# A change to a kernel

A Trainium2 kernel in raw Bass. Each change is traced through the code before it is run; then its result is given, and at the end why.

## The inputs

From the reference program:

~~~python
D_MODEL = 1024
BATCH = 1
SEQ = 512
DEPTH = 1
H_A = 8
DQK_A = D_MODEL // 16
DV_A = D_MODEL // 8
QK_A = H_A * DQK_A
V_A = H_A * DV_A
CHUNK = 64
CONV_K = 4
H_B = 8
HD_B = D_MODEL // 8
W_B = H_B * HD_B
QBLK = 128
D_FF = 4 * D_MODEL
EPS = 1e-6
IN_SIZES = (QK_A, QK_A, V_A, V_A, H_A, H_A, W_B, W_B, W_B, D_MODEL, D_MODEL)
IN_COLS = sum(IN_SIZES)
MLA_HEADS = 8
MLA_Q_RANK = 256
MLA_KV_RANK = 128
MLA_NOPE_DIM = 64
MLA_ROPE_DIM = 32
MLA_QK_DIM = MLA_NOPE_DIM + MLA_ROPE_DIM
MLA_V_DIM = 64
MLA_WIDTH = MLA_HEADS * MLA_V_DIM
DSA_HEADS = 8
DSA_KV_HEADS = 2
DSA_HEAD_DIM = 64
DSA_WIDTH = DSA_HEADS * DSA_HEAD_DIM
DSA_ROT_DIM = DSA_HEAD_DIM // 4
IDX_HEADS = 8
IDX_DIM = 32
IDX_ROT_DIM = IDX_DIM // 4
INDEX_TOPK_MAX = 256
ROPE_THETA = 500000.0
Q_BLOCK = 128
NORM_EPS = 1e-6
D_IN = sum(IN_SPLITS)
_drawn_inputs = setup_inputs
def setup_inputs(seed=0):
    out = dict(first_inputs(seed))
    for name, value in second_inputs(seed + 1).items():
        if name != "x":
            out[name + "_2"] = value
    return out
def setup_inputs(seed=0):
    import zlib
    import numpy as np
    out = dict(_drawn_inputs(seed))
    spreads = {}
    factors = {'b_gate': 8.0,
     'sb_q_norm_g': 3.314,
     'sb_k_norm_g': 3.095,
     'norm_gain_2': 8.0,
     'b_merge_2': 41.744,
     'mla_q_norm_2': 8.0,
     'mla_kv_norm_2': 8.0,
     'mla_q_gain_2': 8.0,
     'mla_k_gain_2': 8.0,
     'dsa_q_gain_2': 8.0,
     'dsa_k_gain_2': 8.0}
    for name, (base, spread) in spreads.items():
        noise = np.random.default_rng([zlib.crc32(name.encode()), seed]).standard_normal(out[name].shape)
        drawn = base * np.exp(spread * noise) if base else spread * noise
        out[name] = __import__('jax').numpy.asarray(drawn.astype(out[name].dtype))
    for name, factor in factors.items():
        out[name] = (out[name] * factor).astype(out[name].dtype)
    return out
~~~

## The kernel

This version passes the check below. Parts that the changes do not touch are left out, as marked.

~~~python
from contextlib import ExitStack
import numpy as np
import concourse.bass as bass
from concourse import mybir
F32 = mybir.dt.float32
F32R = mybir.dt.float32r
ALU = mybir.AluOpType
ACT = mybir.ActivationFunctionType
AX = mybir.AxisListType
P = 128
SEQ = 512
TB = SEQ // P
DM = 1024
KT = DM // P
HEADS = 8
FF = 4096
CHUNKS = FF // DM
EPS = 1e-6
# ... lines 19 to 30 left out
TRI = {0: 0, 1: 512, 3: 896, 2: 1024}
TRI_COLS = 1280
QK_M = 96
NOPE = 64
D_D = 64
# ... lines 36 to 60 left out
def program(nc, x_in, wall, gains, head_par, sb_gains, b_if, *rest):
    *block2_in, out = rest
    with ExitStack() as ctx:
        def sb(name, shape, dt=F32):
            return ctx.enter_context(nc.sbuf_tensor(name, shape, dt))
# ... lines 66 to 69 left out
        S = Signals()
        w_raw = sb("w_raw", [P, 2, 4, 512])
        w_hi = sb("w_hi", [P, 2, KT, 512], F32R)
        w_lo = sb("w_lo", [P, 2, KT, 512], F32R)
        h_hi = sb("h_hi", [P, KT, SEQ], F32R)
        h_lo = sb("h_lo", [P, KT, SEQ], F32R)
        ident = sb("ident", [P, P])
        mean = sb("mean", [P, P])
        ones = sb("ones", [P, P])
        ones_r = sb("ones_r", [P, P], F32R)
        eps = sb("eps", [P, 1])
        gain = sb("gain", [P, 3 * KT])
        ss = sb("ss", [P, 3, TB])
        lnv = sb("lnv", [P, 3, TB])
        rstd = sb("rstd", [P, 3, TB])
        K = 1024
        base = (nc.sbuf_base + 31) // 32 * 32
        slab = sb("slab", [P, 90 * 256])
        def at(name, offset, shape, dt=F32):
            return nc.alloc_sbuf_tensor_at(name, shape, dt, offset=base + int(offset))
        y_hi = at("y_hi", 0, [P, KT, SEQ], F32R)
        y_lo = at("y_lo", 16 * K, [P, KT, SEQ], F32R)
        sp_hi = at("sp_hi", 32 * K, [P, TRI_COLS], F32R)
        sp_lo = at("sp_lo", 37 * K, [P, TRI_COLS], F32R)
# ... lines 94 to 105 stand in the diff
        par = sb("par", [P, 7])
# ... lines 107 to 112 stand in the diff
        act_hi = at("act_hi", 0, [P, KT, SEQ], F32R)
        act_lo = at("act_lo", 16 * K, [P, KT, SEQ], F32R)
        relu = at("relu", 32 * K, [P, 2, SEQ])
        relu_sq = at("relu_sq", 36 * K, [P, 2, SEQ])
        (g_i, g_f, g_abs, g_ls, g_F, g_a, g_G, g_m, one_row) = [
            at(f"gate_row{i}", (16 + 2 * i) * K, [HEADS, SEQ]) for i in range(9)]
        g_out = at("g_out", 40 * K, [HEADS, 2, SEQ])
        bif = sb("bif", [HEADS, 2])
        (positions, inv_freq, wide_gains, c_gains, b_merge) = block2_in
        cosine = sb("cosine", [P, TB, N_FREQ])
        sine = sb("sine", [P, TB, N_FREQ])
        c_gain = sb("c_gain", [P, 3])
        merge_bias = sb("merge_bias", [P, 2 * KT])
        c_ss = sb("c_ss", [P, 21, HEADS])
        w_idx = sb("w_idx", [P, TB, HEADS])
        top8 = sb("top8", [P, 3, 8])
        tick = sb("tick", [P, 33])
        mx = sb("mx", [P, 2, TB])
        row_sum = sb("row_sum", [P, 2, TB])
# ... lines 132 to 161 left out
        gain_qa, gain_ka, gain_qb, gain_kb = [at(f"gain_w{i}", (88 * 1024 + 384 * i), [P, d])
                                              for i, d in enumerate((96, 96, 64, 64))]
# ... lines 164 to 169 left out
        x2_d = nc.dram_tensor("x2", [SEQ, DM], F32, kind="Internal").ap()
        gates_d = nc.dram_tensor("gates", [3 * KT, P, SEQ], F32, kind="Internal").ap()
        o_d = nc.dram_tensor("heads_out", [KT, P, SEQ], F32, kind="Internal").ap()
        def bcast(ap, shape):
            return ap.broadcast_to(shape)
# ... lines 175 to 186 left out
            PIECES.append((q_b3[:, t:t + 1], 1, HEADS, D_D))
        P_KB, P_A, P_QB = 8, 9, 17
        LOW = {3: 0, 2: 512, 0: 896, 1: 1024}
        TOPB = {1: 1024, 2: 512, 3: 0}
# ... lines 191 to 197 stand in the diff
        def load_half(g, half, first=False):
            if not first:
                nc.sync.wait_ge(S["w_lo_done"], 2 * g + half - 1)
            nc.sync.dma_start(w_raw[:, half], wall[bass.ds(g, 1), :, 4 * half:4 * half + 4, :]
                              .rearrange("a p k n -> p (a k) n")).then_inc(S[f"w_landed{half}"], 16)
        def split_hi(g, slot, half, first=False, used=None):
# ... lines 204 to 206 left out
            nc.scalar.activation(w_hi[:, slot, 4 * half:4 * half + 4, :], w_raw[:, half], ACT.Copy)\
# ... lines 208 to 214 left out
        def project(g, slot, n, bank, j, tokens=False, act=None, kts=KT, k0=0, first=False, ready=None,
# ... lines 216 to 220 left out
            for k in range(kts):
# ... lines 222 to 229 left out
                for q, (w, a) in enumerate(((w_hi, a_hi), (w_hi, a_lo), (w_lo, a_hi))):
# ... lines 231 to 234 left out
                    mm = nc.tensor.matmul(proj[:, bank, :], lhsT, rhs, start=(k == 0 and q == 0),
                                          stop=(k == kts - 1 and q == 2))
            return mm
        def made(mm):
            mm.then_inc(S["tile_made"], 1)
# ... lines 240 to 243 left out
        def norm_rstd(r, t):
# ... lines 245 to 250 left out
            nc.scalar.activation(rstd[:, r, t:t + 1], lnv[:, r, t:t + 1], ACT.Exp, scale=-0.5).then_inc(S["norm_rstd"], 1)
# ... lines 252 to 259 left out
        def norm_lo(r, k):
            nc.vector.wait_ge(S["norm_hi"], KT * r + k + 1)
            nc.vector.scalar_tensor_tensor(h_lo[:, k], norm_bank(k), gain[:, KT * r + k:KT * r + k + 1],
                                           h_hi[:, k], ALU.mult, ALU.subtract).then_inc(S["norm_lo"], 1)
        def norm_pe(r, tiles_before):
            if tiles_before:
                nc.tensor.wait_ge(S["tile_free"], tiles_before)
            for t in range(TB):
                nc.tensor.wait_ge(S["norm_scaled"], TB * r + t + 1)
                for k in range(KT):
                    mm = nc.tensor.transpose(norm_bank(k)[:, t * P:(t + 1) * P], xs[:, t, k * P:(k + 1) * P], ident[:, :])
                    if t == TB - 1:
                        mm.then_inc(S["norm_turned"], 1)
        pos_b = pos_f[:, :, None].broadcast_to([P, TB, N_FREQ])
        freq_b = freqs[:, None, :].broadcast_to([P, TB, N_FREQ])
        A3, T3, C3 = ang[:, :, :], turns[:, :, :], angles_c[:, :, :]
        ANGLES = [
            (pos_f, lambda v: v.tensor_copy(pos_f[:, :], pos_i[:, :])),
            (ang, lambda v: v.tensor_tensor(A3, pos_b, freq_b, ALU.mult)),
            (turns, lambda v: v.tensor_scalar(T3, A3, 1 / (2 * PI), ROUND, ALU.mult, ALU.add)),
            (turns, lambda v: v.tensor_scalar(T3, T3, ROUND, None, ALU.subtract)),
            (ang, lambda v: v.scalar_tensor_tensor(A3, T3, -TWO_PI_HI, A3, ALU.mult, ALU.add)),
            (ang, lambda v: v.scalar_tensor_tensor(A3, T3, -TWO_PI_LO, A3, ALU.mult, ALU.add)),
            (angles_c, lambda v: v.tensor_scalar(C3, A3, PI / 2, None, ALU.add)),
            (turns, lambda v: v.tensor_scalar(T3, C3, PI, 2 * PI, ALU.is_gt, ALU.mult)),
# ... lines 285 to 303 left out
        def _(pool):
            gp = nc.gpsimd
            for dst, src in ((gain, gains), (hp, head_par), (sbg, sb_gains), (bif, b_if), (c_gain, c_gains), (merge_bias, b_merge),
                             (pos_i, positions), (freqs, inv_freq.broadcast_to([P, N_FREQ]))):
                gp.dma_start(dst[:], src).then_inc(S["par_landed"], 16)
            gp.memset(ident[:, :], 0.0).then_inc(S["c0"], 1)
# ... lines 310 to 315 stand in the diff
                             pattern=[[-1, P]], channel_multiplier=1).then_inc(S["consts"], 1)
            gp.tensor_copy(ones_r[:, :], ones[:, :]).then_inc(S["consts"], 1)
            gp.affine_select(out=tri[:, :], in_=ones[:, :], compare_op=ALU.is_ge, fill=0.0, base=0,
                             pattern=[[-1, P]], channel_multiplier=1).then_inc(S["consts"], 1)
# ... lines 320 to 331 stand in the diff
                for i in range(TB):
                    d = sp[:, TRI[i]:TRI[i] + P]
                    gp.affine_select(out=d, in_=d, compare_op=ALU.is_gt, fill=0.0, base=0,
                                     pattern=[[1, P]], channel_multiplier=-1).then_inc(S["sp_masked"], 1)
                gp.wait_ge(S["p_done"], h + 1)
                for i in range(TB):
                    d = decay[:, TRI[i]:TRI[i] + P]
# ... lines 339 to 341 left out
                for i in range(TB):
                    d = z[:, TRI[i]:TRI[i] + P]
# ... lines 344 to 351 left out
            for i, dst in enumerate((gain_qa, gain_ka, gain_qb, gain_kb)):
                d = dst.shape[1]
                gp.dma_start(dst[:, :], wide_gains[i:i + 1, 0:d].broadcast_to([P, d])).then_inc(S["wide_landed"], 16)
# ... lines 355 to 358 left out
            for t in range(TB):
                gp.wait_ge(S["c_scaled"], P_A + 2 * t + 2)
                gp.tensor_tensor(k_a3[:, t:t + 1], k_a3[:, t:t + 1],
                                 gain_ka[:, None, None, :].broadcast_to([P, 1, HEADS, QK_M]), ALU.mult)\
                    .then_inc(S["ka_gained"], 1)
            for kind, (q, k, v, d) in enumerate(((q_a2, k_a2, v_a2, QK_M), (q_b2, k_b2, v_b2, D_D))):
                for c in range(4):
                    B = 4 * kind + c
# ... lines 367 to 408 left out
                    if B == 6:
                        gp.wait_ge(S["o_landed"], 32)
                        for i in range(4):
                            gp.tensor_tensor(o_all[:, i], o_all[:, i], g_all[:, i], ALU.mult).then_inc(S["o_times_g"], 1)
# ... lines 413 to 426 left out
        def _(act):
            a = nc.scalar
            x_tiles = x_in.rearrange("(t p) d -> p t d", p=P)
            for t in range(TB):
                a.dma_start(x_res[:, t], x_tiles[:, t]).then_inc(S[f"x_first{t}"], 16)
# ... lines 432 to 438 stand in the diff
            for hf in (0, 1):
                split_hi(0, 0, hf, first=True)
            for u in range(2):
                a.activation(mx[:, u, 0:1], eps[:, :], ACT.Copy).then_inc(S[f"o_sb{u}"], 1)
# ... lines 443 to 452 left out
            a.activation(g_abs[:, :], g_f[:, :], ACT.Abs).then_inc(S["rows_act"], 1)
            a.wait_ge(S["rows_act"], 1)
            a.activation(g_abs[:, :], g_abs[:, :], ACT.Exp, scale=-1.0).then_inc(S["rows_act"], 1)
            a.wait_ge(S["rows_act"], 2)
            a.activation(g_abs[:, :], g_abs[:, :], ACT.Ln, bias=1.0).then_inc(S["rows_act"], 1)
# ... lines 458 to 462 left out
            a.activation(g_out[:, 1, :], g_m[:, :], ACT.Exp, scale=-1.0).then_inc(S["rows_act"], 1)
            a.wait_ge(S["rows_stored"], 16)
            with a.Fori(0, HEADS) as h:
# ... lines 466 to 469 left out
                for j, (raw, sq) in enumerate(((q_b, sq_q), (k_b, sq_k))):
                    a.wait_ge(S["tile_made"], n + j + 1)
                    a.wait_ge(S["head_done"], h + 1)
                    a.activation(raw[:, :], proj[:, j], ACT.Copy)
                    a.activation(sq[:, :], proj[:, j], ACT.Square).then_inc(S["tile_free"], 1)
# ... lines 475 to 477 left out
                a.activation(qk_pad[:, 3:3 + SEQ], proj[:, 0], ACT.Copy).then_inc(S["tile_free"], 1)
                for j, sq in enumerate((sq_q, sq_k)):
                    a.wait_ge(S["ssq_made"], 2 * h + j + 1)
                    a.activation(sq[:, :], pa[:, 512 * j:512 * (j + 1)], ACT.Ln, bias=eps[:, 0:1]).then_inc(S["rms_ln"], 1)
                    a.wait_ge(S["rms_ln"], 2 * h + j + 1)
                    a.activation(sq[:, :], sq[:, :], ACT.Exp, scale=-0.5).then_inc(S["rms_b"], 1)
                a.wait_ge(S["tile_made"], n + 4)
                a.activation(v_bT[:, :], proj[:, 1], ACT.Copy).then_inc(S["tile_free"], 1)
                split_hi(ga + 2, 1, 0)
                a.wait_ge(S["z_made"], h + 1)
                a.activation(z[:, :], pa[:, 0:TRI_COLS], ACT.Copy, scale=HD_B ** -0.5).then_inc(S["z_sb"], 1)
                a.wait_ge(S["z_sb"], h + 1)
                a.wait_ge(S["conv"], 4 * h + 4)
                a.activation(sp[:, :], z[:, :], ACT.Abs).then_inc(S["sp_act"], 1)
                a.wait_ge(S["sp_act"], 3 * h + 1)
                a.activation(sp[:, :], sp[:, :], ACT.Exp, scale=-1.0).then_inc(S["sp_act"], 1)
                a.wait_ge(S["sp_act"], 3 * h + 2)
                a.activation(sp[:, :], sp[:, :], ACT.Ln, bias=1.0).then_inc(S["sp_act"], 1)
                a.wait_ge(S["tile_made"], n + 5)
                a.activation(v_aT[:, :], proj[:, 0], ACT.Copy).then_inc(S["tile_free"], 1)
                a.activation(silu[:, :], conv[:, :], ACT.Sigmoid).then_inc(S["silu_sig"], 1)
# ... lines 499 to 505 stand in the diff
                a.wait_ge(S["arg_a"], 4 * h + 4)
                a.activation(decay[:, :], decay[:, :], ACT.Exp).then_inc(S["decay_exp"], 1)
                a.wait_ge(S["tile_made"], n + 7)
                a.activation(gate_a[:, :], proj[:, 0], ACT.Copy).then_inc(S["tile_free"], 1)
# ... lines 510 to 521 stand in the diff
                a.wait_ge(S["tile_made"], n + 8)
                a.activation(gate_b[:, :], proj[:, 1], ACT.Sigmoid, bias=par[:, 6:7]).then_inc(S["tile_free"], 1)
            a.preload_act_table_set("natural_log_exp_and_others")
            for g in range(G_OUT, G_MLP):
# ... lines 526 to 532 left out
            with a.Fori(0, CHUNKS) as c:
                g = G_MLP + 4 * c
                n = T_MLP + 16 * c
                for gg in range(2):
                    split_hi(g + gg + 1, gg % 2, 0)
                    for j in range(4):
# ... lines 539 to 546 left out
                        a.activation(act_hi[:, i], relu[:, i % 2], ACT.Square).then_inc(S["a_hi_done"], 1)
# ... lines 548 to 558 left out
            def evac(n, dst, src=None, wait=None):
                a.wait_ge(S["tile_made"], n + 1)
                a.activation(dst, proj[:, n % 2, 0:512] if src is None else src, ACT.Copy).then_inc(S["tile_free"], 1)
            def split(g):
                for hf in (0, 1):
                    split_hi(g, g % 2, hf)
            def square(p):
# ... lines 566 to 569 left out
                a.activation(o.rearrange("p (t h d) -> p t h d", t=T, h=h), x, ACT.Square).then_inc(S["c_squared"], 1)
            def root(p):
# ... lines 572 to 574 left out
                a.activation(r, r, ACT.Ln, bias=eps[:, 0:1], scale=1.0 / d).then_inc(S["c_ln"], 1)
                a.wait_ge(S["c_ln"], p + 1)
                a.activation(r, r, ACT.Exp, scale=-0.5).then_inc(S["c_root"], 1)
# ... lines 578 to 589 left out
            for m in range(3):
                a.wait_ge(S["c_turned"], m + 1)
                dst = cq_hi[:, m] if m < 2 else ckv_hi[:, 0]
                a.activation(dst, pa[:, 512 * m:512 * (m + 1)], ACT.Copy, scale=c_gain[:, m:m + 1]).then_inc(S["c_hi"], 1)
# ... lines 594 to 600 left out
            for t in range(TB):
# ... lines 602 to 604 left out
                a.activation(q_a2[:, t, 512:768], proj[:, 1, 0:256], ACT.Copy).then_inc(S["tile_free"], 1)
# ... lines 606 to 641 left out
            def head_turns(u, B, d):
                X = (pa, pm)[u]
# ... lines 644 to 652 left out
            def head_pT(u, B):
                X = (pa, pm)[u]
                a.wait_ge(S[f"p_turned{u}"], B + 1)
                a.activation(pT[u][:, :], X[:, 0:TRI_COLS], ACT.Copy).then_inc(S[f"pT_sb{u}"], 1)
            def head_out(u, B):
                X = (pa, pm)[u]
# ... lines 659 to 662 left out
            def gate(c, s, i):
# ... lines 664 to 667 left out
                a.activation(gate_st[:, q], proj[:, q], ACT.Copy).then_inc(S["tile_free"], 1)
# ... lines 669 to 671 left out
            for kind, d in enumerate((QK_M, D_D)):
                with a.Fori(0, 2) as b:
                    for s in range(2):
# ... lines 675 to 691 left out
                        a.dma_start(o_d[bass.ds(B, 1)].rearrange("a p n -> p (a n)"), o_st[:, :]).then_inc(S["o_stored"], 16)
            a.wait_ge(S["tile_free"], T_BR)
            def gated(kind, steps):
                for i in steps:
                    if i < 4:
                        a.wait_ge(S["o_times_g"], 4 * kind + i + 1)
                        a.activation(g_all[:, 4 * kind + i], g_all[:, 4 * kind + i], ACT.Sigmoid).then_inc(S["g_sig"], 1)
                    if i >= 1:
                        a.wait_ge(S["o_gated"], 4 * kind + i)
                        a.activation(h_hi[:, 4 * kind + i - 1], o_all[:, 4 * kind + i - 1], ACT.Copy).then_inc(S["oh_hi"], 1)
# ... lines 702 to 714 left out
            for j in range(KT):
                a.wait_ge(S["merged"], j + 1)
                a.activation(mg_hi[:, j], m_all[:, KT + j], ACT.Copy).then_inc(S["mg_hi"], 1)
# ... lines 718 to 720 left out
        def _(dve):
# ... lines 722 to 735 left out
            for i, (dst, op) in enumerate(ANGLES):
# ... lines 737 to 739 left out
            v.wait_ge(S["rows_act"], 3)
            v.scalar_tensor_tensor(g_ls[:, :], g_f[:, :], 0.0, g_abs[:, :], ALU.min, ALU.subtract).then_inc(S["rows_dve"], 1)
            v.wait_ge(S["rows_dve"], 1)
            v.tensor_tensor_scan(g_F[:, :], one_row[:, :], g_ls[:, :], 0.0, ALU.mult, ALU.add).then_inc(S["rows_dve"], 1)
            v.wait_ge(S["rows_dve"], 2)
            v.tensor_tensor(g_a[:, :], g_i[:, :], g_F[:, :], ALU.subtract).then_inc(S["rows_a"], 1)
            v.wait_ge(S["rows_a"], 1)
            v.tensor_tensor_scan(g_G[:, :], g_a[:, :], g_a[:, :], 0.0, ALU.max, ALU.max).then_inc(S["rows_dve"], 1)
            v.wait_ge(S["rows_dve"], 3)
            v.tensor_tensor(g_m[:, :], g_F[:, :], g_G[:, :], ALU.add).then_inc(S["rows_m"], 1)
# ... lines 750 to 762 stand in the diff
                for j, (raw, r) in enumerate(((q_b, sq_q), (k_b, sq_k))):
# ... lines 764 to 770 stand in the diff
                for j in range(1, 4):
                    v.wait_ge(S["conv"], 4 * h + j)
                    v.scalar_tensor_tensor(conv[:, :], qk_pad[:, j:j + SEQ], par[:, j:j + 1], conv[:, :],
                                           ALU.mult, ALU.add).then_inc(S["conv"], 1)
# ... lines 775 to 781 stand in the diff
                v.wait_ge(S["silu_sig"], h + 1)
                v.tensor_tensor(silu[:, :], silu[:, :], conv[:, :], ALU.mult).then_inc(S["silu_done"], 1)
                v.wait_ge(S["sp_masked"], 4 * h + 4)
                v.tensor_copy(sp_hi[:, :], sp[:, :]).then_inc(S["sp_hi"], 1)
# ... lines 786 to 788 left out
                v.wait_ge(S["s_made"], h + 1)
                v.wait_ge(S["decay_exp"], h + 1)
                v.scalar_tensor_tensor(decay[:, :], pm[:, 0:TRI_COLS], DQK_A ** -0.5, decay[:, :], ALU.mult, ALU.mult)\
# ... lines 792 to 818 stand in the diff
                v.tensor_tensor(y_lo[:, bass.ds(h, 1), :].rearrange("p a n -> p (a n)"), scl[:, :], yh, ALU.subtract)\
                    .then_inc(S["head_done"], 1)
            v.wait_ge(S["head_done"], HEADS + 1)
            v.memset(eps[:, :], EPS).then_inc(S["x_area_free"], 1)
            for g in range(G_OUT, G_MLP):
                for hf in (0, 1):
                    split_lo(g + 1, (g + 1) % 2, hf)
                for t in range(TB):
# ... lines 827 to 831 left out
                    v.tensor_tensor(xx, xx, proj[:, t % 2], ALU.add).then_inc(S["tile_free"], 1)
# ... lines 833 to 836 left out
            with v.Fori(0, CHUNKS) as c:
                g = G_MLP + 4 * c
                n = T_MLP + 16 * c
                for gg in range(2):
                    split_lo(g + gg + 1, gg % 2, 0)
                    for j in range(4):
                        i = 4 * gg + j
                        v.wait_ge(S["tile_free"], n + i + 1)
                        v.tensor_tensor(relu_sq[:, i % 2], relu[:, i % 2], relu[:, i % 2], ALU.mult).then_inc(S["a_sq"], 1)
# ... lines 846 to 850 left out
                for gg in range(2, 4):
                    for hf in (0, 1):
                        split_lo(g + gg + 1, gg % 2, hf)
                    for t in range(TB):
# ... lines 855 to 858 left out
                        v.tensor_tensor(xx, xx, proj[:, t % 2], ALU.add).then_inc(S["tile_free"], 1)
# ... lines 860 to 863 left out
            def norm_sum(p):
                x, T, h, d = PIECES[p]
                v.wait_ge(S["c_squared"], p + 1)
                v.tensor_reduce(c_ss[:, p, 0:T * h], squares[p % 2][:, 0:T * h * d].rearrange("p (r d) -> p r d", d=d),
                                AX.X, ALU.add).then_inc(S["c_summed"], 1)
            def norm_mult(p):
# ... lines 870 to 872 left out
                v.tensor_tensor(x, x, r, ALU.mult).then_inc(S["c_scaled"], 1)
            def norm_gain(p, row):
                x, T, h, d = PIECES[p]
                v.wait_ge(S["c_scaled"], p + 1)
                v.tensor_tensor(x, x, row[:, None, None, :].broadcast_to([P, T, h, d]), ALU.mult).then_inc(S["c_gained"], 1)
            rope_n = [0]
            def rope(x, h, o, half, f0, tiles=slice(0, TB)):
# ... lines 880 to 885 left out
                for dst, xx, w in ((A_, x1, c), (B_, x2, s_), (C_, x2, c), (D_, x1, s_)):
                    v.tensor_tensor(dst, xx, w, ALU.mult).then_inc(S["rope"], 1)
                v.wait_ge(S["rope"], 6 * rope_n[0] + 4)
                v.tensor_tensor(x1, A_, B_, ALU.subtract).then_inc(S["rope"], 1)
                v.tensor_tensor(x2, C_, D_, ALU.add).then_inc(S["rope"], 1)
                rope_n[0] += 1
            def split(g):
                for hf in (0, 1):
                    split_lo(g, g % 2, hf)
# ... lines 895 to 903 left out
            for m in range(3):
                v.wait_ge(S["c_hi"], m + 1)
                dst, hi = (cq_lo[:, m], cq_hi[:, m]) if m < 2 else (ckv_lo[:, 0], ckv_hi[:, 0])
# ... lines 907 to 968 left out
            def head_max(u, B, mask, scale):
                X = (pa, pm)[u]
# ... lines 971 to 977 left out
            def head_norm(u, B):
# ... lines 979 to 981 left out
                for i in range(TB):
                    x = p_sb[u][:, LOW[i]:LOW[i] + P * (i + 1)]
                    v.tensor_scalar(x, x, row_sum[:, u, i:i + 1], None, ALU.mult).then_inc(S[f"p_norm{u}"], 1)
# ... lines 985 to 992 left out
            for kind in range(2):
                scale = (QK_M if kind == 0 else D_D) ** -0.5
# ... lines 995 to 1008 left out
                if kind == 0:
                    v.wait_ge(S["top_out"], 49)
                    v.tensor_copy(idx[:, LOW[0]:LOW[0] + P], causal[:, 384:512]).then_inc(S["mask"], 1)
                    for i in range(1, TB):
                        x = idx[:, LOW[i]:LOW[i] + P * (i + 1)]
                        v.tensor_scalar(x, x, TAKEN / 2, NEG, ALU.is_gt, ALU.mult).then_inc(S["mask"], 1)
                    v.wait_ge(S["mask"], 4)
            def gated(kind):
                for i in range(4 * kind, 4 * kind + 4):
                    v.wait_ge(S["g_sig"], i + 1)
                    v.wait_ge(S["o_times_g"], i + 1)
                    v.tensor_tensor(o_all[:, i], o_all[:, i], g_all[:, i], ALU.mult).then_inc(S["o_gated"], 1)
# ... lines 1021 to 1030 left out
            for j in range(2 * KT):
                n = T_BR + j
                if j == 2:
                    for i in range(4, 8):
                        if i in (4, 7):
                            v.wait_ge(S["o_landed1" if i == 4 else "o_landed2"], 16)
                        v.tensor_tensor(o_all[:, i], o_all[:, i], g_all[:, i], ALU.mult).then_inc(S["o_times_g"], 1)
# ... lines 1038 to 1048 left out
                v.tensor_tensor(m_all[:, j], proj[:, j % 2], m_all[:, j], ALU.mult).then_inc(S["tile_free"], 1)
                if j >= KT:
                    i = j - KT
                    v.wait_ge(S["tile_free"], n + 1)
                    v.tensor_tensor(m_all[:, j], m_all[:, j], m_all[:, i], ALU.add).then_inc(S["merged"], 1)
# ... lines 1054 to 1059 left out
            for j in range(KT):
                n = T_FIN + j
                v.wait_ge(S["tile_free"], n)
                v.wait_ge(S["tile_made"], n + 1)
                xx = x_fin[:, j % 4, 512 * (j // 4):512 * (j // 4 + 1)]
                v.tensor_tensor(xx, xx, proj[:, j % 2], ALU.add).then_inc(S["tile_free"], 1)
# ... lines 1066 to 1080 stand in the diff
                def tile(j):
                    made(project(ga + j // 4, (1 + j // 4) % 2, n + j, j % 2, j % 4))
                def triangle(out_, lhsT, rhs, rows=P):
                    for i in range(TB):
                        mm = t_.matmul(out_[:, TRI[i]:TRI[i] + SEQ - P * i], lhsT[0:rows, P * i:P * (i + 1)],
                                       rhs[0:rows, P * i:], start=True, stop=True)
                    return mm
                def weighted(out_, keys, weights):
                    for i in range(TB):
                        mm = t_.matmul(out_[:, P * i:SEQ], keys(i), weights[:, TRI[i]:TRI[i] + SEQ - P * i],
                                       start=(i == 0), stop=(i == TB - 1))
                    return mm
# ... lines 1093 to 1096 left out
                for j, sq in enumerate((sq_q, sq_k)):
                    t_.wait_ge(S["tile_free"], n + j + 1)
                    t_.matmul(pa[:, 512 * j:512 * (j + 1)], mean[:, :], sq[:, :], start=True, stop=True).then_inc(S["ssq_made"], 1)
                tile(3)
                t_.wait_ge(S["qk_normed"], 2 * h + 2)
# ... lines 1102 to 1107 stand in the diff
                mm.then_inc(S["v_turned"], 1)
                tile(5)
                t_.wait_ge(S["v_sb"], 2 * h + 2)
                t_.wait_ge(S["ka_landed"], 16 * h + 16)
                triangle(pm, k_a, silu, DQK_A).then_inc(S["s_made"], 1)
                tile(6)
                t_.wait_ge(S["sp_lo"], h + 1)
                for i in range(TB):
                    mms = [(tri_r if i2 == i else ones_r, i2, s_) for i2 in range(i, TB - 1) for s_ in (sp_hi, sp_lo)]
                    mms.append((tri if i == TB - 1 else ones, TB - 1, sp))
                    for q, (w, i2, s_) in enumerate(mms):
                        mm = t_.matmul(pa[:, TRI[i] + P * (i2 - i):TRI[i] + SEQ - P * i], w[:, :],
# ... lines 1120 to 1130 stand in the diff
            for g in range(G_OUT, G_MLP):
                for t in range(TB):
                    i = 4 * (g - G_OUT) + t
                    made(project(g, g % 2, T_OUT + i, i % 2, t, tokens=True, act=(y_hi, y_lo),
# ... lines 1135 to 1153 left out
            for m in range(3):
                for t in range(TB):
                    mm = t_.transpose(pa[:, 512 * m + P * t:512 * m + P * (t + 1)], t_c[:, t, P * m:P * (m + 1)], ident[:, :])
                mm.then_inc(S["c_turned"], 1)
            tokens(G_K, T_K, (2, 3))
            t_.wait_ge(S["c_lo"], 3)
            for t in range(TB):
                for q, (act_, kts, k0) in enumerate((((cq_hi, cq_lo), 2, 0), ((cq_hi, cq_lo), 2, 2),
# ... lines 1162 to 1167 left out
            for t in range(TB):
                mm = t_.transpose(pa[:, P * t:P * (t + 1)], t_k[:, t, 0:P], ident[:, :])
            mm.then_inc(S["ki_turned"], 1)
            for g in range(2):
                for t in range(TB):
                    mm = t_.transpose(pm[:, 512 * g + P * t:512 * g + P * (t + 1)], t_k[:, t, P * (g + 2):P * (g + 3)], ident[:, :])
            mm.then_inc(S["qi_turned"], 1)
            tokens(G_Q, T_Q, (1,))
            for h in range(HEADS):
                X = pm if h % 2 else pa
# ... lines 1178 to 1184 left out
                for i in range(TB):
                    mm = t_.matmul(X[:, LOW[i]:LOW[i] + P * (i + 1)], t_c[rows, i, P * g:P * (g + 1)],
                                   t_c[rows, 0:i + 1, 256:384], start=True, stop=True)
                mm.then_inc(S["idx_made"], 1)
# ... lines 1189 to 1191 left out
            def head_turn(u, B, d):
                X = (pa, pm)[u]
# ... lines 1194 to 1196 left out
                for w, st in enumerate((q_st[u], k_st[u])):
                    for t in range(TB):
                        mm = t_.transpose(X[0:d, 512 * w + P * t:512 * w + P * (t + 1)], st[:, t, 0:d], ident[:, :])
                mm.then_inc(S[f"qk_turned{u}"], 1)
            def head_scores(u, B, d):
                X = (pa, pm)[u]
                t_.wait_ge(S[f"qk_sb{u}"], 2 * B + 2)
                for i in range(TB):
                    mm = t_.matmul(X[:, LOW[i]:LOW[i] + P * (i + 1)], qT[u][0:d, P * i:P * (i + 1)],
                                   kT[u][0:d, 0:P * (i + 1)], start=True, stop=True)
                mm.then_inc(S[f"scores{u}"], 1)
            def head_pT(u, B):
                X = (pa, pm)[u]
                t_.wait_ge(S[f"p_norm{u}"], 4 * B + 4)
                for j in range(TB):
                    for i in range(j, TB):
                        o = TRI[j] + P * (i - j)
                        mm = t_.transpose(X[:, o:o + P], p_sb[u][:, LOW[i] + P * j:LOW[i] + P * (j + 1)], ident[:, :])
                mm.then_inc(S[f"p_turned{u}"], 1)
            def head_pv(u, B):
                X = (pa, pm)[u]
                t_.wait_ge(S[f"pT_sb{u}"], B + 1)
                t_.wait_ge(S[f"v_staged{u}"], 2 * B + 2)
                for i in range(TB):
                    mm = t_.matmul(X[:, P * i:SEQ], v_st[u][:, i, :], pT[u][:, TRI[i]:TRI[i] + SEQ - P * i],
# ... lines 1222 to 1251 left out
def lay_out(v):
# ... lines 1253 to 1256 left out
    q_a, k_a, v_a, o_a, i_a, f_a, q_b, k_b, v_b, g_a, g_b = np.split(k_tiles(one["w_in"]), np.cumsum(sizes)[:-1], axis=2)
# ... lines 1258 to 1278 left out
    (c_q, c_kv, k_pe, gate_a, q_b, k_b, v_b, gate_b, q_i, k_i, w_i, m_a, m_b) = np.split(
        k_tiles(one["w_in_2"]), np.cumsum(sizes)[:-1], axis=2)
# ... lines 1281 to 1322 left out
~~~

## The check

Each version is built for the chip and then run in the instruction-level simulator with its race detector on. The run must end, and the outputs must be finite and agree with the reference within bounds. A version can fail by a data race, a semaphore race, a deadlock, NaN or inf, wrong values, a read of memory that it has not written, or a refusal by the build. The simulator fills memory that was never written with NaN and refuses most reads of bytes that still belong to an earlier tile.

## Change 1, to the kernel above

~~~diff
--- before.py
+++ after.py
@@ -94,12 +94,12 @@
         z = at("z", 42 * K, [P, TRI_COLS])
         sp = at("sp", 47 * K, [P, TRI_COLS])
         decay = at("decay", 52 * K, [P, TRI_COLS])
-        bc = at("bc", 57 * K, [P, 2, SEQ])
-        names = "q_b k_b sq_q sq_k conv silu k_a v_bT v_aT v_b v_a gate_a gate_b".split()
-        (q_b, k_b, sq_q, sq_k, conv, silu, k_a, v_bT, v_aT, v_b, v_a, gate_a, gate_b) = [
+        bc = at("bc", 57 * K, [P, SEQ])
+        names = "q_b k_b sq_q sq_k conv silu k_a v_bT v_aT v_b gate_o gate_a gate_b".split()
+        (q_b, k_b, sq_q, sq_k, conv, silu, k_a, v_bT, v_aT, v_b, gate_o, gate_a, gate_b) = [
             at(n, (61 + 2 * i) * K, [P, SEQ]) for i, n in enumerate(names)]
-        gate_o = at("gate_o", 87 * K + 128, [P, SEQ])
-        den, num2, scl = sq_q, sq_k, silu
+        v_a = at("v_a", 87 * K, [P, TB, P + 1])
+        y_tok, scl = sq_k, silu
         qk_pad = at("qk_pad", 47 * K, [P, 3 + SEQ])
         tri_r = sb("tri_r", [P, P], F32R)
         tri = at("tri", 89.25 * K, [P, P])
@@ -107,6 +107,9 @@
         hp = sb("hp", [P, HEADS, 7])
         col = sb("col", [P, TB])
         a_col = sb("a_col", [P, TB, HEADS])
+        e_col = sb("e_col", [P, TB, HEADS])
+        tok = sb("tok", [P, 4, TB])
+        floor = sb("floor", [P, TB])
         sbg = sb("sbg", [P, 2])
         x_res = at("x_res", 61 * K, [P, TB, DM])
         xs = at("xs", 44 * K, [P, TB, DM])
@@ -191,7 +194,8 @@
         proj = ctx.enter_context(nc.psum_tensor("proj", [P, 2, 512], F32))
         pa = ctx.enter_context(nc.psum_tensor("pa", [P, 3 * 512], F32))
         pm = ctx.enter_context(nc.psum_tensor("pm", [P, 3 * 512], F32))
-        rows_d = nc.dram_tensor("gate_rows", [HEADS, 2, SEQ], F32, kind="Internal").ap()
+        rows_d = nc.dram_tensor("gate_rows", [HEADS, SEQ], F32, kind="Internal").ap()
+        by_tok = pm[:, 0:1024].rearrange("p (b n) -> p b n", b=2)[:, :, 0:2 * (P + 1)].rearrange("p b (q n) -> p b q n", q=2)
         block = ctx.enter_context(nc.Block())
         def tiles_by(g):
             return 2 + 4 * g
@@ -310,6 +314,7 @@
             gp.memset(ones[:, :], 1.0).then_inc(S["c0"], 1)
             gp.memset(mean[:, :], 1.0 / P).then_inc(S["consts"], 1)
             gp.memset(eps[:, :], EPS).then_inc(S["consts"], 1)
+            gp.memset(v_a[:, :, P:P + 1], 1.0).then_inc(S["consts"], 1)
             gp.memset(one_row[:, :], 1.0).then_inc(S["consts"], 1)
             gp.wait_ge(S["c0"], 2)
             gp.affine_select(out=ident[:, :], in_=ident[:, :], compare_op=ALU.not_equal, fill=1.0, base=0,
@@ -320,12 +325,12 @@
             gp.affine_select(out=tri_r[:, :], in_=ones[:, :], compare_op=ALU.is_ge, fill=0.0, base=0,
                              pattern=[[-1, P]], channel_multiplier=1).then_inc(S["consts"], 1)
             gp.wait_ge(S["rows_ready"], 1)
-            gp.dma_start(rows_d, g_out[:, :, :]).then_inc(S["rows_stored"], 16)
+            gp.dma_start(rows_d, g_out[:, 0, :]).then_inc(S["rows_stored"], 16)
             gp.wait_ge(S["rows_stored"], 16)
             for h in range(HEADS):
                 if h:
                     gp.wait_ge(S["head_done"], h + 1)
-                gp.dma_start(bc[:, :, :], rows_d[bass.ds(h, 1)].broadcast_to([P, 2, SEQ])).then_inc(S["bc_landed"], 16)
+                gp.dma_start(bc[:, :], rows_d[bass.ds(h, 1)].broadcast_to([P, SEQ])).then_inc(S["bc_landed"], 16)
                 gp.wait_ge(S["silu_done"], h + 1)
                 gp.dma_start(k_a[0:DQK_A, :], silu[DQK_A:P, :]).then_inc(S["ka_landed"], 16)
                 gp.wait_ge(S["sp_done"], h + 1)
@@ -432,7 +437,7 @@
             for i, name in enumerate(("o_stored", "gates_stored0", "gates_stored1")):
                 a.dma_start(tick[:, 24 + 3 * i:27 + 3 * i], c_gains).then_inc(S[name], 16)
             a.preload_act_table_set("natural_log_exp_and_others")
-            a.wait_ge(S["consts"], 7)
+            a.wait_ge(S["consts"], 8)
             for t in range(TB):
                 a.wait_ge(S[f"x_first{t}"], 16)
                 norm_rstd(0, t)
@@ -499,7 +504,7 @@
                 a.preload_act_table_set("natural_log_exp_and_others")
                 a.wait_ge(S["v_turned"], h + 1)
                 a.activation(v_b[:, :], pm[:, 0:512], ACT.Copy).then_inc(S["v_sb"], 1)
-                a.activation(v_a[:, :], pm[:, 512:1024], ACT.Copy).then_inc(S["v_sb"], 1)
+                a.activation(v_a[:, :, 0:P], pm[:, 512:1024].rearrange("p (t n) -> p t n", t=TB), ACT.Copy).then_inc(S["v_sb"], 1)
                 split_hi(ga + 2, 1, 1)
                 a.wait_ge(S["tile_made"], n + 6)
                 a.activation(gate_o[:, :], proj[:, 1], ACT.Copy).then_inc(S["tile_free"], 1)
@@ -510,12 +515,13 @@
                 a.wait_ge(S["arg_b_masked"], 4 * h + 4)
                 a.activation(z[:, :], z[:, :], ACT.Exp).then_inc(S["a_b"], 1)
                 a.wait_ge(S["num_made"], h + 1)
-                a.activation(num2[:, :], pm[:, 0:512], ACT.Square).then_inc(S["num_sq"], 1)
-                a.activation(den[:, :], pm[:, 512:1024], ACT.Abs).then_inc(S["den_abs"], 1)
+                for t in range(TB):
+                    a.activation(y_tok[:, P * t:P * (t + 1)], by_tok[:, t // 2, t % 2, 0:P], ACT.Square,
+                                 accum_out=tok[:, 2, t:t + 1]).then_inc(S["num_sq"], 1)
                 a.wait_ge(S["var_a"], h + 1)
-                a.activation(scl[:, :], scl[:, :], ACT.Ln).then_inc(S["var_ln"], 1)
+                a.activation(tok[:, 3], tok[:, 3], ACT.Ln, scale=1.0 / P).then_inc(S["var_ln"], 1)
                 a.wait_ge(S["var_ln"], h + 1)
-                a.activation(scl[:, :], scl[:, :], ACT.Exp, scale=-0.5).then_inc(S["rms_a"], 1)
+                a.activation(tok[:, 3], tok[:, 3], ACT.Exp, scale=-0.5).then_inc(S["rms_a"], 1)
                 a.wait_ge(S["tile_free"], n + 7)
                 a.activation(gate_o[:, :], gate_o[:, :], ACT.Sigmoid).then_inc(S["gate_sig"], 1)
                 a.activation(gate_a[:, :], gate_a[:, :], ACT.Sigmoid, bias=par[:, 5:6]).then_inc(S["gate_sig"], 1)
@@ -750,13 +756,16 @@
             v.wait_ge(S["rows_act"], 4)
             v.tensor_scalar(g_out[:, 0, :], g_G[:, :], -1.0, None, ALU.mult).then_inc(S["rows_ready"], 1)
             v.wait_ge(S["a_turned"], 1)
-            v.tensor_copy(a_col[:, :, :], pm[:, 0:TB * HEADS].rearrange("p (t h) -> p t h", h=HEADS)).then_inc(S["a_col"], 1)
-            v.wait_ge(S["a_col"], 1)
+            for i, dst in enumerate((a_col, e_col)):
+                v.tensor_copy(dst[:, :, :], pm[:, TB * HEADS * i:TB * HEADS * (i + 1)].rearrange("p (t h) -> p t h", h=HEADS))\
+                    .then_inc(S["a_col"], 1)
+            v.wait_ge(S["a_col"], 2)
             with v.Fori(0, HEADS) as h:
                 ga = G_HEADS + 2 * h
                 v.wait_ge(S["head_done"], h + 1)
                 v.tensor_copy(par[:, :], hp[:, bass.ds(h, 1), :].rearrange("p a n -> p (a n)")).then_inc(S["par_head"], 1)
                 v.tensor_copy(col[:, :], a_col[:, :, bass.ds(h, 1)].rearrange("p t a -> p (t a)")).then_inc(S["par_head"], 1)
+                v.tensor_copy(floor[:, :], e_col[:, :, bass.ds(h, 1)].rearrange("p t a -> p (t a)")).then_inc(S["par_head"], 1)
                 v.memset(qk_pad[:, 0:3], 0.0).then_inc(S["pad_zero"], 1)
                 split_lo(ga + 1, 0, 0)
                 split_lo(ga + 1, 0, 1)
@@ -764,7 +773,7 @@
                     v.wait_ge(S["rms_b"], 2 * h + j + 1)
                     v.scalar_tensor_tensor(raw[:, :], raw[:, :], sbg[:, j:j + 1], r[:, :], ALU.mult, ALU.mult)\
                         .then_inc(S["qk_normed"], 1)
-                v.wait_ge(S["par_head"], 2 * h + 2)
+                v.wait_ge(S["par_head"], 3 * h + 3)
                 v.wait_ge(S["pad_zero"], h + 2)
                 v.wait_ge(S["tile_free"], T_HEADS + 8 * h + 3)
                 v.tensor_scalar(conv[:, :], qk_pad[:, 0:SEQ], par[:, 0:1], None, ALU.mult).then_inc(S["conv"], 1)
@@ -775,7 +784,7 @@
                 split_lo(ga + 2, 1, 0)
                 v.wait_ge(S["bc_landed"], 16 * h + 16)
                 for i in range(TB):
-                    v.tensor_scalar(decay[:, TRI[i]:TRI[i] + SEQ - P * i], bc[:, 0, P * i:], col[:, i:i + 1], 0.0,
+                    v.tensor_scalar(decay[:, TRI[i]:TRI[i] + SEQ - P * i], bc[:, P * i:], col[:, i:i + 1], 0.0,
                                     ALU.add, ALU.min).then_inc(S["arg_a"], 1)
                 v.wait_ge(S["sp_act"], 3 * h + 3)
                 v.scalar_tensor_tensor(sp[:, :], z[:, :], 0.0, sp[:, :], ALU.max, ALU.add).then_inc(S["sp_done"], 1)
@@ -792,27 +801,35 @@
                     .then_inc(S["p_done"], 1)
                 v.wait_ge(S["c_made"], h + 1)
                 v.tensor_tensor(z[:, :], z[:, :], pa[:, 0:TRI_COLS], ALU.subtract).then_inc(S["arg_b_done"], 1)
-                v.wait_ge(S["den_abs"], h + 1)
-                v.tensor_tensor(den[:, :], den[:, :], bc[:, 1, :], ALU.max).then_inc(S["den_dve"], 1)
-                v.wait_ge(S["den_dve"], 2 * h + 1)
-                v.tensor_tensor(den[:, :], den[:, :], den[:, :], ALU.mult).then_inc(S["den_dve"], 1)
-                v.wait_ge(S["den_dve"], 2 * h + 2)
-                v.wait_ge(S["num_ssq"], h + 1)
-                v.scalar_tensor_tensor(scl[:, :], den[:, :], EPS, pm[:, 1024:1536], ALU.mult, ALU.add).then_inc(S["var_a"], 1)
+                v.wait_ge(S["num_made"], h + 1)
+                for i, (sign, least) in enumerate(((-1.0, floor[:, :]), (1.0, tok[:, 0]))):
+                    if i:
+                        v.wait_ge(S["den_dve"], 3 * h + 1)
+                    v.scalar_tensor_tensor(tok[:, 0].rearrange("p (b q) -> p b q", b=2), by_tok[:, :, :, P], sign,
+                                           least.rearrange("p (b q) -> p b q", b=2), ALU.mult, ALU.max)\
+                        .then_inc(S["den_dve"], 1)
+                v.wait_ge(S["den_dve"], 3 * h + 2)
+                v.scalar_tensor_tensor(tok[:, 1], tok[:, 0], EPS * P, tok[:, 0], ALU.mult, ALU.mult).then_inc(S["den_dve"], 1)
+                v.wait_ge(S["den_dve"], 3 * h + 3)
+                v.wait_ge(S["num_sq"], 4 * h + 4)
+                v.tensor_tensor(tok[:, 3], tok[:, 1], tok[:, 2], ALU.add).then_inc(S["var_a"], 1)
                 v.wait_ge(S["rms_a"], h + 1)
-                v.scalar_tensor_tensor(scl[:, :], pm[:, 0:512], par[:, 4:5], scl[:, :], ALU.mult, ALU.mult).then_inc(S["y"], 1)
+                v.tensor_tensor(y_tok[:, :].rearrange("p (b q n) -> p b q n", b=2, q=2), by_tok[:, :, :, 0:P],
+                                tok[:, 3].rearrange("p (b q) -> p b q", b=2)[:, :, :, None].broadcast_to([P, 2, 2, P]),
+                                ALU.mult).then_inc(S["y_tok"], 1)
+                v.wait_ge(S["y_turned"], h + 1)
                 v.wait_ge(S["gate_sig"], 2 * h + 1)
-                v.wait_ge(S["y"], 5 * h + 1)
-                v.tensor_tensor(scl[:, :], scl[:, :], gate_o[:, :], ALU.mult).then_inc(S["y"], 1)
+                v.scalar_tensor_tensor(scl[:, :], pm[:, 1024:1536], par[:, 4:5], gate_o[:, :], ALU.mult, ALU.mult)\
+                    .then_inc(S["y"], 1)
                 v.wait_ge(S["gate_sig"], 2 * h + 2)
-                v.wait_ge(S["y"], 5 * h + 2)
+                v.wait_ge(S["y"], 4 * h + 1)
                 v.tensor_tensor(scl[:, :], scl[:, :], gate_a[:, :], ALU.mult).then_inc(S["y"], 1)
                 v.wait_ge(S["pv_b_made"], h + 1)
                 v.wait_ge(S["tile_free"], T_HEADS + 8 * h + 8)
                 v.tensor_tensor(gate_b[:, :], pa[:, 0:512], gate_b[:, :], ALU.mult).then_inc(S["y"], 1)
-                v.wait_ge(S["y"], 5 * h + 4)
+                v.wait_ge(S["y"], 4 * h + 3)
                 v.tensor_tensor(scl[:, :], scl[:, :], gate_b[:, :], ALU.add).then_inc(S["y"], 1)
-                v.wait_ge(S["y"], 5 * h + 5)
+                v.wait_ge(S["y"], 4 * h + 4)
                 yh = y_hi[:, bass.ds(h, 1), :].rearrange("p a n -> p (a n)")
                 v.tensor_copy(yh, scl[:, :]).then_inc(S["y_hi"], 1)
                 v.wait_ge(S["y_hi"], h + 1)
@@ -1066,15 +1083,18 @@
         @block.tensor
         def _(pe):
             t_ = nc.tensor
-            t_.wait_ge(S["consts"], 7)
+            t_.wait_ge(S["consts"], 8)
             norm_pe(0, 0)
             for j in (0, 1):
                 made(project(G_GATES, 0, j, j, j, first=True, ready=("norm_lo", 0) if j == 0 else None))
             t_.wait_ge(S["rows_a"], 1)
             for t in range(TB):
-                mm = t_.transpose(pm[:, HEADS * t:HEADS * (t + 1)], g_a[:, t * P:(t + 1) * P], ident[0:HEADS, 0:HEADS])
+                t_.transpose(pm[:, HEADS * t:HEADS * (t + 1)], g_a[:, t * P:(t + 1) * P], ident[0:HEADS, 0:HEADS])
+            t_.wait_ge(S["rows_act"], 4)
+            for t in range(TB):
+                mm = t_.transpose(pm[:, HEADS * (TB + t):HEADS * (TB + t + 1)], g_out[:, 1, t * P:(t + 1) * P],
+                                  ident[0:HEADS, 0:HEADS])
             mm.then_inc(S["a_turned"], 1)
-            t_.wait_ge(S["a_col"], 1)
             with t_.Fori(0, HEADS) as h:
                 n = T_HEADS + 8 * h
                 ga = G_HEADS + 2 * h
@@ -1102,6 +1122,7 @@
                 triangle(pa, k_b, q_b).then_inc(S["z_made"], 1)
                 tile(4)
                 t_.wait_ge(S["tile_free"], n + 5)
+                t_.wait_ge(S["a_col"], 2)
                 for m, vT in enumerate((v_bT, v_aT)):
                     for i in range(TB):
                         mm = t_.transpose(pm[:, 512 * m + P * i:512 * m + P * (i + 1)], vT[:, P * i:P * (i + 1)], ident[:, :])
@@ -1120,11 +1141,17 @@
                                        s_[:, TRI[i2]:TRI[i2] + SEQ - P * i2], start=(q == 0), stop=(q == len(mms) - 1))
                 mm.then_inc(S["c_made"], 1)
                 t_.wait_ge(S["p_masked"], 4 * h + 4)
-                weighted(pm[:, 0:512], lambda i: v_a[:, P * i:P * (i + 1)], decay)
-                weighted(pm[:, 512:1024], lambda i: ones[:, :], decay).then_inc(S["num_made"], 1)
+                for t in range(TB):
+                    for i in range(t + 1):
+                        o = TRI[i] + P * (t - i)
+                        mm = t_.matmul(by_tok[:, t // 2, t % 2, :], decay[:, o:o + P], v_a[:, i, :],
+                                       start=(i == 0), stop=(i == t))
+                mm.then_inc(S["num_made"], 1)
                 tile(7)
-                t_.wait_ge(S["num_sq"], h + 1)
-                t_.matmul(pm[:, 1024:1536], mean[:, :], num2[:, :], start=True, stop=True).then_inc(S["num_ssq"], 1)
+                t_.wait_ge(S["y_tok"], h + 1)
+                for t in range(TB):
+                    mm = t_.transpose(pm[:, 1024 + P * t:1024 + P * (t + 1)], y_tok[:, P * t:P * (t + 1)], ident[:, :])
+                mm.then_inc(S["y_turned"], 1)
                 t_.wait_ge(S["a_b"], h + 1)
                 weighted(pa[:, 0:512], lambda i: v_b[:, P * i:P * (i + 1)], z).then_inc(S["pv_b_made"], 1)
             t_.wait_ge(S["head_done"], HEADS)
~~~

### Trace

1. Hunks in order.
- SBUF: `bc` becomes [P, SEQ]; `gate_o` takes the 81K slot; `v_a` moves to 87K as [P, 4, 129]; `y_tok` aliases `sq_k`.
- New `e_col`, `tok` [P,4,4], `floor` [P,4].
- `rows_d` becomes [HEADS, SEQ]; new PSUM view `by_tok` over `pm[:, 0:1024]`.
- Pool: memset of `v_a[:, :, 128]`, one more `consts` increment; both DMAs shrink to row 0.
- Act: `consts` 8; copy into `v_a[:, :, 0:P]`; four Squares with `accum_out`, `num_sq` 4 per head; Ln and Exp on `tok[:, 3]`; `den_abs` removed.
- DVE: `a_col` counts 2; `par_head` 3 per head; `den_dve` 3 per head; new `y_tok`, `y_turned`; `y` 4 per head.
- PE: `consts` 8; four more transposes after `rows_act` 4; `a_col` wait moved into the loop; per-token matmuls; transposes into `pm[:, 1024:1536]`; `num_ssq` removed.

2. Layout. `v_a` takes 4 × 129 × 4 = 2064 bytes: 89088 to 91152. `tri` starts at 89.25K = 91392, `gate_b` ends at 89088, `x_res` covers 61K to 77K, `xs` 44K to 60K. The ones column, memset once, is therefore overlapped by none of these printed tensors during block 1. `gain_qa` at 88K overlaps `v_a`, as it overlapped the old `gate_o` (87K+128 to 89K+128); the wait before its DMA is left out. The new `sb` tensors add 128 + 64 + 16 bytes. The layout holds.

3. `consts`. Increments: `mean`, `eps`, `v_a`, `one_row`, `ident`, `ones_r`, `tri`, `tri_r` = 8. Act and PE wait for all 8, so PE's read of the ones column is ordered. Any DVE wait on `consts` lies in lines 722 to 735, left out.

4. Preamble transposes. `g_out[:, 1, :]` is written by the Exp that is the fourth `rows_act` increment; PE waits for 4. Outputs go to `pm[:, 32:64]`, 8 columns each. `a_turned` rides on the last one, and the Trainium skill (PSUM — Partial Sum Buffer) states that matmuls start and complete in program order. DVE copies both halves after `a_turned`, then waits `a_col` 2. With the PE wait moved, does anything write `pm` bank 0 earlier? Before `t_.wait_ge(S["a_col"], 2)` the printed loop writes only `proj` and `pa`; the first `pm` write is the `vT` transposes directly after it. Closed by that wait.

5. Counts. `par_head`: waits 3, 12, 24 at h = 0, 3, 7, all reached. `den_dve`: 1, 2, 3 at h = 0, up to 24 at h = 7. `num_sq`: 4h+4. `y` has four increments per head (gate_o product, gate_a product, gate_b product, add); waits 4h+1, 4h+3, 4h+4 are each reachable. Chain: `num_made` → Squares → `var_a` → Ln, Exp → `rms_a` → `y_tok` → `y_turned`. Act's `a_b` increment comes before its `num_made` wait, so PE's later `a_b` wait adds no cycle. `tile(7)` is freed by Act's last Sigmoid, which needs nothing from later DVE lines. No deadlock appears in these lines.

6. Accumulation in `by_tok`. t = 0 writes bank 0 columns 0 to 128, t = 1 bank 0 columns 129 to 257, t = 2 and 3 the same in bank 1. Each group ends before the next `start=True`, which clears bits and leaves data, so t = 0's result survives. For t = 3, i = 2: o = 1024 + 128 = 1152, to 1280, within `TRI_COLS`. For t = 1, i = 0: o = 128. The lhsT is keys × queries, giving tokens on partitions; column 128 is the denominator. The maths agrees with the old form: max(|den|, floor), and (EPS·P·den² + Σnum²)/P equals EPS·den² + mean(num²). `par[:, 4:5]` is applied after the transpose, per feature, as before.

7. Overwrites. The matmuls replace `pm` banks 0 and 1 after `p_masked`, which follows DVE's read of `pm[:, 0:TRI_COLS]` through `p_done`. The transposes into bank 2 follow `y_tok`, later still. `y_tok` (`sq_k`) is written by Act as scratch, then by DVE after `num_sq`; Act's next-head write to `sq_k` waits on `head_done`. These are ordered.

8. Readers after `num_made`. Old code: ScalarE read banks 0 and 1 (Square, Abs), and DVE's first read of bank 0 came only after `rms_a`, while its bank 2 read was a different bank. The `den_abs` wait that led DVE's block is gone. New code:
- Act: `a.wait_ge(S["num_made"], h + 1)`, then four Squares reading `by_tok[:, t // 2, t % 2, 0:P]`: bank 0 (t = 0, 1), bank 1 (t = 2, 3), all 128 partitions.
- DVE: `v.wait_ge(S["num_made"], h + 1)`, then two `scalar_tensor_tensor` reading `by_tok[:, :, :, P]`: columns 128 and 257 of banks 0 and 1, all partitions.

Does anything order these two sets? DVE's `num_sq` wait stands after both PSUM reads, just before `tok[:, 3]`. Act waits on no DVE semaphore between `num_made` and its Squares; its earlier `arg_b_masked` wait covers only DVE work that precedes these reads, and `var_a` comes after them. At h = 0 both engines are released by the same increment to 1. The Trainium skill (PSUM — Partial Sum Buffer) states that two engines in the same bank × quadrant collide, ScalarE read against VectorE read included and at disjoint columns too, with an error raised and mostly wrong data for the readers. In raw Bass only a written wait would separate them, and the printed lines hold none. This is an unordered same-bank pair on every head.

9. Remaining places. DVE's `y_tok` product reads banks 0 and 1 after `rms_a`, which follows `num_sq`: ordered. Each new DVE instruction has one PSUM input only. Its operands have at most three free dims. `accum_out` into `tok[:, 2, t]` is read after `num_sq` 4h+4; whether the accumulator restarts per instruction, and whether a 129-column fp32 matmul output at column 129 is accepted by the build, the Trainium skill does not say beyond the 512-column and element-alignment limits, which are met.

10. Weighing. Counts, indices and maths hold. The one fault shown by the printed lines is step 8: ScalarE and VectorE access `pm` banks 0 and 1 with no order, present on every schedule from head 0. A build refusal over the odd-width matmul is possible but unsupported. The forecast is a PSUM bank conflict reported as a data race, with some chance that read against read goes unflagged and the version passes.

Verdict before the run: it fails with a data race (chance of passing: 30 in 100).

### Result

The version failed with a data race.

~~~text
PsumBankConflict: PSUM bank conflict (core 0): Activation READ(pm) and the earlier DVE READ(pm) both use PSUM bank 5, partitions 0-31, and nothing orders them: the earlier instruction is DVE instruction #64 and engine Activation is only synchronized with DVE instructions through #62.
Prior Instruction I-2024 : DVE TensorScalarPtr wait:S[den_dve]>=R[DVE_tmp_2021] out=[dt.float32@tok_set:[[16, 128], [1, 4]]] in=[dt.float32@pm_set+128:[[1536, 128], [512, 2], [129, 2]], 1, dt.float32@tok_set:[[16, 128], [1, 4]]] op0=AluOpType.mult reverse0=False op1=AluOpType.max reverse1=False apply_transpose=False is_tensor_scalar_addr=False is_scalar_tensor_tensor=True is_tensor_tensor_scan=False negate_second_output=False  update:S[den_dve]++1
Current Instruction I-772 : ACT Activation wait:S[num_made]>=R[Activation_tmp_682] out=[dt.float32@sq_k_60_set:[[512, 128], [1, 128]], dt.float32@tok_set+8:[[16, 128], [1, 1]]] in=[dt.float32@pm_set:[[1536, 128], [1, 128]], 0, 1, 0] func=ActivationFunctionType.Square  update:S[num_sq]++1
~~~

## Trying a fix

Step 8 found this fault. The Activation READ is the t = 0 Square, at `pm` offset 0. The DVE READ is the second `scalar_tensor_tensor` (sign 1.0, columns 128 and 257), DVE instruction #64. Activation is synchronized only through #62, and `num_made` releases both engines.

~~~diff
--- before.py
+++ after.py
@@ -803,4 +803,5 @@
                 v.tensor_tensor(z[:, :], z[:, :], pa[:, 0:TRI_COLS], ALU.subtract).then_inc(S["arg_b_done"], 1)
                 v.wait_ge(S["num_made"], h + 1)
+                v.wait_ge(S["num_sq"], 4 * h + 4)
                 for i, (sign, least) in enumerate(((-1.0, floor[:, :]), (1.0, tok[:, 0]))):
                     if i:
@@ -812,5 +813,4 @@
                 v.scalar_tensor_tensor(tok[:, 1], tok[:, 0], EPS * P, tok[:, 0], ALU.mult, ALU.mult).then_inc(S["den_dve"], 1)
                 v.wait_ge(S["den_dve"], 3 * h + 3)
-                v.wait_ge(S["num_sq"], 4 * h + 4)
                 v.tensor_tensor(tok[:, 3], tok[:, 1], tok[:, 2], ALU.add).then_inc(S["var_a"], 1)
                 v.wait_ge(S["rms_a"], h + 1)
~~~

All four Squares finish before DVE first reads `by_tok`, and Activation's next reads of `pm` come after `head_done`. No count changes, and the Squares wait on nothing later in DVE, so no cycle arises. The sum in `tok[:, 2]` stays ordered before `var_a`. What remains is a fault hidden behind this one: the ones column of `v_a` overwritten by a tensor in a left-out line, or the accumulator sums. Chance of passing: 84 in 100.

The patched version passed the check.

The run confirms that the two readers are now ordered on every head and that this check finds no second fault behind the first; the patched version was not run on a chip. The patch cures the fault. It gives up the overlap of DVE's denominator reads, and of the one `scalar_tensor_tensor` into `tok[:, 1]` that follows, with the Squares. The kept `v.wait_ge(S["num_made"], h + 1)` is now redundant, since `num_sq` is raised only after `num_made`.

## Why change 1 failed

The rule is the one that step 8 cites: two engines in one bank × quadrant collide, read against read and at disjoint columns included. A chip would be harmed whenever the reads overlap, with status 1004 and mostly wrong data.

In the kernel before the change, DVE's first read of `pm[:, 0:512]` after `num_made` waited on `rms_a`, which follows Act's Square and Abs.

The trace in hindsight. The forecast was right, by the real cause, and step 8 decided it. The result settles the doubt of step 10: the checker does flag read against read. The patched version keeps the 129-column matmuls and `accum_out`, so the build accepts them and the simulator gives values within bounds, which settles step 9's doubts for this check only; on a chip they are not run. Steps 2 and 3 rested partly on left-out lines (the wait before the `gain_qa` DMA, any DVE wait on `consts`).

To carry over. When a raw Bass change gives ScalarE and VectorE new reads of one PSUM result, check whether both wait only on the producer's semaphore. Accesses of two engines to the same bank and quadrant, reads as well as writes, need an order between them, by a direct wait or through a chain of waits, even at different columns.
